# A change to a kernel

A Trainium2 kernel in Tile. Each change is traced through the code before it is run; then its result is given, and at the end why.

## The inputs

From the reference program:

~~~python
D_MODEL = 1024
BATCH = 1
SEQ = 256
DEPTH = 1
CHUNK = 64
Q_BLOCK = 2 * CHUNK
HEAD_DIM = 64
CONV_CH = 256
CONV_W = 3
SB_HEADS = 6
FOX_HEADS = 6
SB_DIM = SB_HEADS * HEAD_DIM
FOX_DIM = FOX_HEADS * HEAD_DIM
D_MIX = CONV_CH + SB_DIM + FOX_DIM
D_IN = 3 * CONV_CH + 3 * SB_DIM + 3 * FOX_DIM + FOX_HEADS
N_MOD = 6
N_EXPERTS = 32
TOP_K = 4
D_EXPERT = D_MODEL
SWIGLU_ALPHA = 1.702
SWIGLU_LIMIT = 7.0
EPS = 1e-6
kernel_name = 'hybrid_conv_stickbreak_fox_moe_adaln'
_drawn_inputs = setup_inputs
def setup_inputs(seed: int = 0) -> dict:
    key = jax.random.key(seed)
    ks = jax.random.split(key, 24)
    nrm = jax.random.normal
    f32 = jnp.float32
    L, D, E = DEPTH, D_MODEL, N_EXPERTS
    return {
        'x': nrm(ks[0], (BATCH, SEQ, D), f32),
        'c': nrm(ks[1], (BATCH, D), f32),
        'norm1_g': 1.0 + 0.05 * nrm(ks[2], (L, D), f32),
        'w_ada': 0.5 * D ** -0.5 * nrm(ks[3], (L, D, N_MOD * D), f32),
        'b_ada': 0.02 * nrm(ks[4], (L, N_MOD * D), f32),
        'w_in': D ** -0.5 * nrm(ks[5], (L, D, D_IN), f32),
        'conv_w': CONV_W ** -0.5 * nrm(ks[6], (L, CONV_W, CONV_CH), f32),
        'sb_q_g': 1.0 + 0.05 * nrm(ks[7], (L, HEAD_DIM), f32),
        'sb_k_g': 1.0 + 0.05 * nrm(ks[8], (L, HEAD_DIM), f32),
        'fox_q_g': 1.0 + 0.05 * nrm(ks[9], (L, HEAD_DIM), f32),
        'fox_k_g': 1.0 + 0.05 * nrm(ks[10], (L, HEAD_DIM), f32),
        'fox_f_b': 2.0 + 0.5 * nrm(ks[11], (L, FOX_HEADS), f32),
        'out_norm_g': 1.0 + 0.05 * nrm(ks[12], (L, D_MIX), f32),
        'w_out': D_MIX ** -0.5 * nrm(ks[13], (L, D_MIX, D), f32),
        'norm2_g': 1.0 + 0.05 * nrm(ks[14], (L, D), f32),
        'router_w': D ** -0.5 * nrm(ks[15], (L, D, E), f32),
        'router_b': 0.01 * nrm(ks[16], (L, E), f32),
        'w_mlp1': D ** -0.5 * nrm(ks[17], (L, E, D, 2 * D_EXPERT), f32),
        'b_mlp1': 0.01 * nrm(ks[18], (L, E, 2 * D_EXPERT), f32),
        'w_mlp2': D_EXPERT ** -0.5 * nrm(ks[19], (L, E, D_EXPERT, D), f32),
        'b_mlp2': 0.01 * nrm(ks[20], (L, E, D), f32),
    }
def setup_inputs(seed=0):
    import zlib
    import numpy as np
    out = dict(_drawn_inputs(seed))
    spreads = {}
    factors = {'sb_q_g': 5.896,
     'sb_k_g': 6.644,
     'fox_q_g': 6.262,
     'fox_k_g': 5.046,
     'router_b': 3.484,
     'b_mlp1': 28.214,
     'b_mlp2': 34.867}
    for name, (base, spread) in spreads.items():
        noise = np.random.default_rng([zlib.crc32(name.encode()), seed]).standard_normal(out[name].shape)
        drawn = base * np.exp(spread * noise) if base else spread * noise
        out[name] = __import__('jax').numpy.asarray(drawn.astype(out[name].dtype))
    for name, factor in factors.items():
        out[name] = (out[name] * factor).astype(out[name].dtype)
    return out
~~~

## The kernel

This version passes the check below. Parts that the changes do not touch are left out, as marked.

~~~python
from contextlib import ExitStack
import concourse.bass as bass
import concourse.tile as tile
from concourse import mybir
from concourse.masks import make_identity
from concourse._compat import with_exitstack
F32 = mybir.dt.float32
F32R = mybir.dt.float32r
BF16 = mybir.dt.bfloat16
I32 = mybir.dt.int32
U32 = mybir.dt.uint32
AF = mybir.ActivationFunctionType
ALU = mybir.AluOpType
AX = mybir.AxisListType
PSUM = bass.MemoryType.PSUM
P = 128
D = 1024
KD = D // P
S = 256
NT = S // P
NE = 32
TOPK = 4
HD = 64
EPS = 1e-6
BIG = -1.0e30
CH = 2048
KINDS = {"l": 5, "h": 8, "x": 2, "c": 3}
RING = "xcclhhhhhhcxhhllll"
CAP = 64
MORE = ((64, 32), (96, 64), (160, 64), (224, 32))
C_C, C_N1, C_N2, C_ON, C_CW, C_G = 0, 8, 16, 24, 32, 38
C_FB, C_RB, C_BC = 42, 48, 80
NP1 = 128
NB = 3 * D
def bcast(ap, n):
    return ap.rearrange("p (a o) -> p a o", o=1).to_broadcast([ap.shape[0], ap.shape[1], n])
@with_exitstack
def trunk(ctx: ExitStack, tc: tile.TileContext, x_d, p1_d, p2_d, be_d, ada_d, win_d, wout_d, w1_d, w2_d, out_d):
    nc = tc.nc
    const = ctx.enter_context(tc.tile_pool(name="const", bufs=1))
    ring = ctx.enter_context(tc.tile_pool(name="ring", bufs=2))
    tmp = ctx.enter_context(tc.tile_pool(name="tmp", bufs=2))
    sm = ctx.enter_context(tc.tile_pool(name="sm", bufs=2))
    psA = ctx.enter_context(tc.tile_pool(name="psA", bufs=2, space=PSUM))
    psB = ctx.enter_context(tc.tile_pool(name="psB", bufs=2, space=PSUM))
    def big(kind, name):
        return ring.tile([P, CH], F32, tag=kind, bufs=KINDS[kind], name=name)
    def t4(name):
        return tmp.tile([P, 1024], F32, tag="t4", bufs=1, name=name)
    def t2k(name, dtype=F32):
        return tmp.tile([P, 512], dtype, tag="t2", name=name)
    def t4o(name):
        return tmp.tile([P, 1024], F32, tag="o", name=name)
    def t1k(name):
        return sm.tile([P, 256], F32, tag="aT", bufs=4, name=name)
    def pa(name):
        return psA.tile([P, 2, 512], F32, tag="A", name=name)
    def pj(name):
        return psB.tile([P, 512], F32, tag="J", name=name)
    def pb(name):
        return psB.tile([P, 512], F32, tag="B", name=name)
    def mm(out, lhsT, rhs, start, stop):
        nc.tensor.matmul(out, lhsT, rhs, start=start, stop=stop, skip_group_check=True)
    def mm3(out, lhsT, rhs, start, stop):
        for i, j in ((0, 0), (0, 1), (1, 0)):
            mm(out, lhsT[i].bitcast(F32R), rhs[j].bitcast(F32R), start and i + j == 0, stop and i == 1)
    def load(src, name, p=P):
        t = big("l", name)[0:p, 0:src.shape[1]]
        nc.sync.dma_start(t, src)
        return t
    def split(t, name):
        hi, lo = big("h", f"{name}h"), big("h", f"{name}l")
        nc.scalar.copy(hi.bitcast(F32R), t)
        nc.vector.tensor_tensor(lo.bitcast(F32R), t, hi, op=ALU.subtract)
        return hi, lo
    def view(pair, pattern, **kw):
        return tuple(t.rearrange(pattern, **kw) for t in pair)
    nc.scalar.preload_act_table_set("natural_log_exp_and_others")
    p1 = const.tile([P, NP1], F32, name="p1")
    nc.scalar.dma_start(p1, p1_d)
    xr = const.tile([P, NT, D], F32, name="xr")
    nc.sync.dma_start(xr, x_d.rearrange("(t p) d -> p t d", p=P))
    fw, ba, rw = (t1k(n) for n in ("fw", "ba", "rw"))
    for i, t in enumerate((fw, ba, rw)):
        nc.scalar.dma_start(t, p2_d[i])
    ident = const.tile([P, P], F32, name="ident")
    make_identity(nc, ident)
    ident3 = const.tile([3 * NE, NE], BF16, name="ident3")
    for i in range(3):
        r = slice(i * NE, (i + 1) * NE)
        nc.vector.tensor_copy(ident3[r, :], ident[r, r])
    ones = const.tile([P, P], F32, name="ones")
    nc.vector.memset(ones, 1.0)
    masks = big("c", "masks").rearrange("p (n c) -> p n c", c=P)
    nones, LT, NGE, zero, BD = (masks[:, i, :] for i in range(5))
    ONGT = masks[:, 5:7, :]
    NSB = masks[:, 7:10, :]
    NFX = masks[:, 10:13, :]
    nc.vector.memset(nones, -1.0)
    nc.vector.memset(zero, 0.0)
    def keep(out, src, fill, sign, op):
        nc.gpsimd.affine_select(out=out, in_=src, compare_op=op, fill=fill, base=0,
                                pattern=[[-sign, P]], channel_multiplier=sign)
    LE = const.tile([P, P], F32, name="LE")
    keep(LE, ones, 0.0, -1, ALU.is_ge)
    keep(LT, ones, 0.0, -1, ALU.is_gt)
    keep(NGE, nones, 0.0, 1, ALU.is_ge)
    nc.vector.memset(ONGT[:, 0, :], 1.0)
    keep(ONGT[:, 1, :], ones, 0.0, 1, ALU.is_gt)
    GT = ONGT[:, 1, :]
    for t, sign, op in ((NSB, -1, ALU.is_gt), (NFX, 1, ALU.is_ge)):
        nc.vector.memset(t[:, 1, :], 0.0)
        for b in (0, 2):
            keep(t[:, b, :], zero, BIG, sign, op)
# ... lines 115 to 117 left out
    SEL = const.tile([P, 1], F32, name="SEL")
    nc.vector.memset(SEL, 0.0)
    for j in range(4):
        nc.vector.memset(SEL[32 * j:32 * j + 1, :], 1.0)
    SELE = const.tile([P, NE], F32, name="SELE")
    for j in range(4):
        r = slice(32 * j, 32 * j + 32)
        nc.vector.tensor_copy(SELE[r, :], ident[r, r])
    SEL6 = SELE[:, 0:6]
    slots = const.tile([P, S], F32, name="slots")
    iote = const.tile([P, NE], F32, name="iote")
    for t, base in ((slots, 1), (iote, 0)):
        n = t.shape[1]
        ints = t2k(f"iota{base}", I32)[:, 0:n]
        nc.gpsimd.iota(ints, pattern=[[1, n]], base=base, channel_multiplier=0)
        nc.vector.tensor_copy(t, ints)
    epsc = const.tile([P, 1], F32, name="epsc")
    nc.vector.memset(epsc, EPS)
    def rsqrt_mean(out, in_, n):
        nc.scalar.activation(out, in_, AF.Ln, scale=1.0 / n, bias=epsc)
        nc.scalar.activation(out, out, AF.Exp, scale=-0.5)
    hT2 = tuple(big("c", f"hT{i}").rearrange("p (k s) -> p k s", k=KD) for i in "hl")
    ada, win, wout, raw = {}, {}, {}, {}
    order = "a0 a4 w0 a1 a5 w6 a2 a6 w1 w7 a3 a7 w2 w3 a8 a12 w4 a9 a16 w5 a10 a13 w8 a11 a17 w9 a14 a18 w10 a15 a19 w11 a20 a21 a22 a23 b0 b1 o0 o1 o2 o3"
    for one in order.split():
        kind, c = one[0], int(one[1:])
        if kind == "b":
            raw[c] = load(be_d[:, 2 * D * c:min(NB, 2 * D * c + 2 * D)], one, 3 * NE)
        else:
            tiles, src = {"a": (ada, ada_d), "w": (win, win_d), "o": (wout, wout_d)}[kind]
            tiles[c] = load(src[c], one)
    silu = const.tile([P, KD], F32, name="silu")
    nc.scalar.activation(silu, p1[:, C_C:C_C + KD], AF.Exp, scale=-1.0)
    nc.vector.tensor_scalar(silu, silu, 1.0, None, op0=ALU.add)
    nc.vector.reciprocal(silu, silu)
    nc.vector.tensor_mul(silu, silu, p1[:, C_C:C_C + KD])
    def ada_pe(c, ps):
        w = ada[c].rearrange("p (k n) -> p k n", k=KD)
        for h in range(2):
            for j in range(4):
                k = 2 * j + h
                mm(ps[32 * j:32 * j + 32, :], silu[:, k:k + 1].to_broadcast([P, 32]), w[:, k, :], h == 0, h == 1)
    def ada_dve(c):
        w = ada[c].rearrange("p (k n) -> p k n", k=KD)
        part = sm.tile([P, 256], F32, tag="partp", bufs=3, name=f"part{c}")
        nc.vector.tensor_scalar(part, w[:, 0], silu[:, 0:1], None, op0=ALU.mult)
        for k in range(1, KD):
            nc.vector.scalar_tensor_tensor(part, w[:, k], silu[:, k:k + 1], part, op0=ALU.mult, op1=ALU.add)
        return part
    def ada_cols(m, c, cols, ps, part, add):
        for j in range(2):
            mm(ps[:, j:j + 1], part[:, j * P:(j + 1) * P], add, True, True)
        b = C_BC + 8 * m + 2 * c
        nc.vector.tensor_tensor(cols[:, 2 * c:2 * c + 2], ps, p1[:, b:b + 2], op=ALU.add)
    def one_plus(s, gain, c):
        cs = slice(2 * c, 2 * c + 2)
        nc.vector.scalar_tensor_tensor(s[:, cs], s[:, cs], 1.0, p1[:, gain + 2 * c:gain + 2 * c + 2],
                                       op0=ALU.add, op1=ALU.mult)
    xn = big("x", "xn").rearrange("p (t d) -> p t d", t=NT)
    hT = big("x", "hT").rearrange("p (k s) -> p k s", k=KD)
    for t in range(NT):
        ss = sm.tile([P, 1], F32, tag="ss", name=f"n1ss{t}")
        nc.scalar.activation(t4(f"n1j{t}"), xr[:, t, :], AF.Square, accum_out=ss)
        rsqrt_mean(ss, ss, D)
        nc.vector.tensor_scalar(xn[:, t, :], xr[:, t, :], ss, None, op0=ALU.mult)
    t1 = const.tile([P, KD], F32, name="t1")
    s1 = const.tile([P, KD], F32, name="s1")
    def modulation1(c, fill):
        tr = pb(f"hTps{c}").rearrange("p (k s) -> p k s", k=2)
        for i in range(2):
            for t in range(NT):
                k = 2 * c + i
                nc.tensor.transpose(tr[:, i, t * P:(t + 1) * P], xn[:, t, k * P:(k + 1) * P], ident)
        ps = pa(f"adaps{c}")[:, :, 0:256]
        part = t2k(f"part{c}").rearrange("p (m n) -> p m n", m=2)
# ... lines 193 to 195 left out
        fill()
        ac = pb(f"ac{c}")
        for m, cols in ((0, t1), (1, s1)):
            ada_cols(m, c, cols, ac[:, 2 * m:2 * m + 2], part[:, m, :], SEL)
        one_plus(s1, C_N1, c)
        for i in range(2):
            k = 2 * c + i
            nc.vector.tensor_scalar(hT[:, k, :], tr[:, i, :], s1[:, k:k + 1], t1[:, k:k + 1], op0=ALU.mult, op1=ALU.add)
            nc.scalar.copy(hT2[0][:, k, :].bitcast(F32R), hT[:, k, :])
            nc.vector.tensor_tensor(hT2[1][:, k, :].bitcast(F32R), hT[:, k, :], hT2[0][:, k, :], op=ALU.subtract)
    gains = const.tile([P, 4], F32, name="gains")
    nc.vector.tensor_copy(gains, p1[:, C_G:C_G + 4])
    for j in (0, 2):
        nc.vector.tensor_scalar(gains[:, j:j + 1], p1[:, C_G + j:C_G + j + 1], HD ** -0.5, None, op0=ALU.mult)
    class Proj:
        def __init__(self, c, ps=None):
            self.c, self.ps = c, pj(f"pr{c}") if ps is None else ps
            self.w = view(split(win[c], f"win{c}"), "p (k n) -> p k n", k=KD)
            self.k = 0
        def steps(self, n=KD):
            a, b = (hT2, self.w) if 6 <= self.c <= 8 else (self.w, hT2)
            for k in range(self.k, self.k + n):
                for j in range(2):
                    mm3(self.ps[:, j * S:(j + 1) * S], [x[:, k, j * P:(j + 1) * P] for x in a], [x[:, k, :] for x in b],
                        k == 0 and j == 0, k == KD - 1)
            self.k += n
            return self.ps
    def proj(c):
        return Proj(c).steps()
    def v_cols(ps, c):
        at = (c - 6) * S
        nc.scalar.copy(v[:, :, at:at + S], ps.rearrange("p (t n) -> p t n", t=NT))
    def qk_norm(ps, i):
        sq = t2k(f"qksq{i}")
        nc.scalar.activation(sq, ps, AF.Square)
        ps2 = pb(f"qkss{i}")
        mm(ps2, BD, sq, True, True)
        rsqrt_mean(sq, ps2, HD)
        mixer, pair = i // 3, i % 3
        for j in range(2):
            nc.vector.scalar_tensor_tensor(qk[mixer][:, 2 * pair + j, :], ps[:, j * S:(j + 1) * S],
                                           gains[:, 2 * mixer + j:2 * mixer + j + 1],
                                           sq[:, j * S:(j + 1) * S], op0=ALU.mult, op1=ALU.mult)
    def two(t):
        return t[:, 0:768].rearrange("p (h s) -> p h s", h=2), t[:, 1024:1792].rearrange("p (h s) -> p h s", h=2)
    def sb_scores(pair):
        q, k = qk[0][:, 2 * pair, :], qk[0][:, 2 * pair + 1, :]
        ps = pa(f"sb{pair}")
# ... lines 244 to 260 left out
    def sb_weights(ps, e, r):
        for j in range(2):
            mm(ps[:, j, 0:384], NGE, r[:, j, :], False, False)
            mm(ps[:, j, P:S], nones, r[:, j, 256:384], False, True)
        for j in range(2):
            nc.vector.tensor_tensor(e[:, j, :], ps[:, j, 0:384], NSB.rearrange("p b s -> p (b s)"), op=ALU.add)
        nc.scalar.activation(e, e, AF.Exp)
        return e
    def values(w, chunk):
        ps = pb(f"pv{chunk}")
        head = 2 * (chunk - 2)
        for t in range(NT):
            for j in range(2):
                o = ps[64 * j:64 * j + 64, 0:256] if t == 0 else ps[64 * j:64 * j + 64, P:S]
                rhs = w[:, j, 0:256] if t == 0 else w[:, j, 256:384]
                mm(o, v[:, t, (head + j) * HD:(head + j + 1) * HD], rhs, t == 0, t == 1)
        sq = t4o(f"hn{chunk}")
        nc.scalar.copy(sq[:, 512:512 + S], ps[:, 0:S])
        nc.scalar.activation(sq[:, 0:S], sq[:, 512:512 + S], AF.Square)
        return sq
    def head_norm(sq, chunk):
        ps = pb(f"hnps{chunk}")
        mm(ps[:, 0:S], BD, sq[:, 0:S], True, True)
        rsqrt_mean(sq[:, 256:256 + S], ps[:, 0:S], HD)
        nc.vector.scalar_tensor_tensor(yT[:, chunk, :], sq[:, 512:512 + S], p1[:, C_ON + chunk:C_ON + chunk + 1],
                                       sq[:, 256:256 + S], op0=ALU.mult, op1=ALU.mult)
    logf = const.tile([P, NT, 6], F32, name="logf")
    def forget_gate():
        ps = pb("flog")
        for h in range(2):
            for j in range(4):
                k = 2 * j + h
                mm(ps[32 * j:32 * j + 32, :S], fw[:, 32 * k:32 * k + 32], hT[:, k, :], h == 0, h == 1)
        part = sm.tile([P, 256], F32, tag="part", name="flogp")
        nc.scalar.copy(part, ps[:, :S])
        ps = pb("flogt")
        for t in range(NT):
            mm(ps[:, 8 * t:8 * t + 6], part[:, t * P:(t + 1) * P], SEL6, True, True)
        f = sm.tile([P, NT, 6], F32, tag="f", name="f")
        g = sm.tile([P, NT, 6], F32, tag="f", name="g")
        nc.vector.tensor_tensor(f, ps[:, 0:16].rearrange("p (t n) -> p t n", t=NT)[:, :, 0:6],
                                p1[:, C_FB:C_FB + 6].rearrange("p (o n) -> p o n", o=1).to_broadcast([P, NT, 6]),
                                op=ALU.add)
        nc.scalar.activation(g, f, AF.Abs)
        nc.scalar.activation(g, g, AF.Exp, scale=-1.0)
        nc.scalar.activation(g, g, AF.Ln, bias=1.0)
        nc.vector.scalar_tensor_tensor(logf, f, 0.0, g, op0=ALU.min, op1=ALU.subtract)
    def fox_scores(pair):
# ... lines 309 to 315 left out
        ps = pa(f"fx{pair}")
# ... lines 317 to 328 left out
        st = sm.tile([P, 2, 3, 2], F32, tag="st", name=f"st{pair}")
# ... lines 330 to 341 left out
    def fox_weights(tt, w, pair):
        ps = pa(f"fxT{pair}")
        wT = tt[:, 0:768].rearrange("p (h s) -> p h s", h=2)
        for j in range(2):
            for b in range(3):
                nc.tensor.transpose(ps[:, j, b * P:(b + 1) * P], w[:, j, b * P:(b + 1) * P], ident)
        nc.scalar.copy(wT, ps[:, :, 0:384])
        return wT
    def conv_taps(ps, b):
        tt = t4o(f"cvt{b}")
        nc.scalar.copy(tt[:, 0:S], ps[:, 0:S])
        vp = tt[:, 256:256 + S + 2]
        nc.vector.memset(vp[:, 0:2], 0.0)
        nc.vector.tensor_mul(vp[:, 2:], tt[:, 0:S], ps[:, S:2 * S])
        cw = p1[:, C_CW + 3 * b:C_CW + 3 * b + 3]
        y = sm.tile([P, S], F32, tag="part", name=f"cy{b}")
        nc.vector.tensor_scalar(y, vp[:, 0:S], cw[:, 0:1], None, op0=ALU.mult)
        nc.vector.scalar_tensor_tensor(y, vp[:, 1:S + 1], cw[:, 1:2], y, op0=ALU.mult, op1=ALU.add)
        nc.vector.scalar_tensor_tensor(y, vp[:, 2:S + 2], cw[:, 2:3], y, op0=ALU.mult, op1=ALU.add)
        return y
    def conv_out(ps, y, b):
        sq = t4o(f"hn{b}")
        nc.vector.tensor_mul(sq[:, 512:512 + S], y, ps[:, b * S:(b + 1) * S])
        nc.scalar.activation(sq[:, 0:S], sq[:, 512:512 + S], AF.Square)
        return sq
    g1 = sm.tile([P, D], F32, tag="xg", bufs=1, name="g1")
    g2 = const.tile([P, 512], F32, name="g2")
    g2q = const.tile([P, 256], F32, name="g2q")
    t2 = const.tile([P, KD], F32, name="t2")
    s2 = const.tile([P, KD], F32, name="s2")
    parts = {}
    def rows(m, c):
        ps = pb(f"adaps{m}{c}")[:, 0:256]
        ada_pe(4 * m + c, ps)
        parts[m, c] = sm.tile([P, 256], F32, tag="part", name=f"part{m}{c}")
        nc.scalar.copy(parts[m, c], ps)
    def gate_row(m, c):
        ps = pb(f"row{m}{c}")[:, 0:256]
        row = c if m == 2 else 4 + c
        mm(ps, SEL.to_broadcast([P, P]), parts.pop((m, c)), True, False)
        mm(ps, ident[:, row:row + 1].to_broadcast([P, P]), ba, False, True)
        if m == 2:
            nc.scalar.copy(g1[:, 256 * c:256 * c + 256], ps)
        else:
            r = slice(0, 64) if c < 2 else slice(64, 128)
            nc.scalar.copy(g2[r, 256 * (c % 2):256 * (c % 2) + 256], ps[r, :])
            nc.scalar.copy(g2q[32 * c:32 * c + 32, :], ps[32 * c:32 * c + 32, :])
    def cols2(m, c):
        parts[m, c] = ada_dve(4 * m + c)
    def mod2(c):
        ps = pb(f"ac2{c}")
        for i, (m, cols) in enumerate(((3, t2), (4, s2))):
            ada_cols(m, c, cols, ps[:, 2 * i:2 * i + 2], parts.pop((m, c)), ones[:, 0:1])
        one_plus(s2, C_N2, c)
    def gated(c):
        for k in range(2):
            wk = wout[c][:, k * D:(k + 1) * D]
            nc.vector.tensor_mul(wk, wk, g1)
        wo[c] = wout[c].rearrange("p (k n) -> p k n", k=2)
    wo = {}
    ops = {}
    def out_proj(t, ks, first=False, last=False, ns=(0, 1)):
        if t not in ops:
            ops[t] = pa(f"op{t}")
        ps = ops[t]
        for i, k in enumerate(ks):
            for n in ns:
                mm(ps[:, n, :], yT[:, k, t * P:(t + 1) * P], wo[k // 2][:, k % 2, n * 512:(n + 1) * 512],
                   first and i == 0, last and i == len(ks) - 1)
    be = const.tile([3 * NE, NB], BF16, name="be")
    def biases(i):
        r = raw[i]
        cs = slice(2 * D * i, 2 * D * i + r.shape[1])
        nc.scalar.copy(be[:, cs], r)
        for p in (2 * NE, NE):
            nc.vector.tensor_tensor(r[0:p], r[0:p], be[0:p, cs], op=ALU.subtract)
            nc.scalar.copy(be[0:p, cs], r[0:p])
    two_ps = pa("pr17")
    ready = [Proj(0)]
    def fill(n):
        for p in ready:
            p.steps(2 * n - p.k)
    modulation1(0, lambda: None)
    modulation1(1, lambda: fill(1))
    ready.append(Proj(6))
    modulation1(2, lambda: fill(2))
    ready += [Proj(1, two_ps[:, 0, :]), Proj(7, two_ps[:, 1, :])]
    modulation1(3, lambda: fill(3))
    qk = [big(k, n).rearrange("p (i s) -> p i s", s=S) for k, n in (("x", "qkSB"), ("h", "qkFX"))]
    v = big("x", "v").rearrange("p (t n) -> p t n", t=NT)
    yT = big("h", "yT").rearrange("p (k s) -> p k s", k=KD)
    for t in (qk[1], yT):
        nc.vector.tensor_copy(t[:, 0, 0:1], ones[:, 0:1])
    for p in (ready[i] for i in (0, 2, 1, 3)):
        p.steps(2)
    forget_gate()
    qk_norm(ready[0].ps, 0)
    v_cols(ready[1].ps, 6)
    qk_norm(ready[2].ps, 1)
    v_cols(ready[3].ps, 7)
    a2 = proj(2)
    s0 = sb_scores(0)
# ... lines 444 to 508 left out
    out_proj(0, (2, 3), first=True)
# ... lines 510 to 514 left out
    xn2 = const.tile([P, NT, D], F32, name="xn2")
    lg = const.tile([P, NT, NE], F32, name="lg")
    top = const.tile([P, NT, 8], F32, name="top")
    idx = const.tile([P, NT, 8], U32, name="idx")
    idf = const.tile([P, NT, 8], F32, name="idf")
    tw = const.tile([P, NT, 8], F32, name="tw")
    rs = const.tile([P, NT, 3], F32, name="rs")
    mask = const.tile([P, NT, NE], F32, name="mask")
    gate = const.tile([P, NT, NE], F32, name="gate")
    ss2 = const.tile([P, NT, 2], F32, name="ss2")
    def residual(t, n):
        cs = slice(512 * n, 512 * n + 512)
        nc.vector.tensor_add(xr[:, t, cs], xr[:, t, cs], ops[t][:, n, :])
        junk = t2k(f"n2j{t}{n}")
        nc.scalar.activation(junk, xr[:, t, cs], AF.Square, accum_out=ss2[:, t, n:n + 1])
    rstd2 = const.tile([P, NT], F32, name="rstd2")
    def norm2(t):
        r = rstd2[:, t:t + 1]
        nc.vector.tensor_add(r, ss2[:, t, 0:1], ss2[:, t, 1:2])
        rsqrt_mean(r, r, D)
        nc.scalar.activation(xn2[:, t, 0:512], xr[:, t, 0:512], AF.Copy, scale=r)
        nc.vector.tensor_scalar(xn2[:, t, 512:D], xr[:, t, 512:D], r, None, op0=ALU.mult)
    h2T = {}
    def turned2(t):
        h2T[t] = t4o(f"h2T{t}").rearrange("p (k s) -> p k s", k=KD)
        for b in range(2):
            ps = pb(f"h2ps{t}{b}")
            for i in range(4):
                k = 4 * b + i
                nc.tensor.transpose(ps[:, i * P:(i + 1) * P], xr[:, t, k * P:(k + 1) * P], ident)
            o = h2T[t][:, 4 * b:4 * b + 4, :]
            ps = ps.rearrange("p (k s) -> p k s", k=4)
            if b:
                nc.vector.tensor_copy(o, ps)
            else:
                nc.scalar.copy(o, ps)
    def route(t):
        ps = pb(f"lg{t}")
        for h in range(2):
            for j in range(4):
                k = 4 * h + j
                mm(ps[32 * j:32 * j + 32, 0:P], rw[:, NE * k:NE * (k + 1)], h2T[t][:, k, :], h == 0, h == 1)
        part = sm.tile([P, 256], F32, tag="part", name=f"lgp{t}")
        nc.scalar.copy(part[:, 0:P], ps[:, 0:P])
        ps = pb(f"lgt{t}")
        mm(ps[:, 0:NE], part[:, 0:P], SELE, True, True)
        nc.vector.scalar_tensor_tensor(lg[:, t, :], ps[:, 0:NE], rstd2[:, t:t + 1], rc, op0=ALU.mult, op1=ALU.add)
        nc.vector.max(top[:, t, :], lg[:, t, :])
        nc.vector.max_index(idx[:, t, :], top[:, t, :], lg[:, t, :])
        nc.vector.tensor_copy(idf[:, t, :], idx[:, t, :])
        for i in range(TOPK):
            one = idf[:, t, i:i + 1]
            if i == 0:
                nc.vector.tensor_scalar(mask[:, t, :], iote, one, None, op0=ALU.is_equal)
            else:
                nc.vector.scalar_tensor_tensor(mask[:, t, :], iote, one, mask[:, t, :], op0=ALU.is_equal, op1=ALU.add)
    def gates(t):
        nc.vector.tensor_scalar(rs[:, t, 0:1], top[:, t, 0:1], -1.0, None, op0=ALU.mult)
        nc.scalar.activation(tw[:, t, 0:TOPK], top[:, t, 0:TOPK], AF.Exp, bias=rs[:, t, 0:1],
                             accum_out=rs[:, t, 1:2])
        nc.vector.reciprocal(rs[:, t, 2:3], rs[:, t, 1:2])
        nc.vector.tensor_scalar(tw[:, t, 0:TOPK], tw[:, t, 0:TOPK], rs[:, t, 2:3], None, op0=ALU.mult)
        for i in range(TOPK):
            one = idf[:, t, i:i + 1]
            w = tw[:, t, i:i + 1]
            if i == 0:
                nc.vector.tensor_scalar(gate[:, t, :], iote, one, w, op0=ALU.is_equal, op1=ALU.mult)
            else:
                gi = sm.tile([P, NE], F32, tag="gi", name=f"gi{t}{i}")
                nc.vector.tensor_scalar(gi, iote, one, w, op0=ALU.is_equal, op1=ALU.mult)
                nc.vector.tensor_add(gate[:, t, :], gate[:, t, :], gi)
    rc = const.tile([P, NE], F32, name="rc")
    ps = pb("rc")
    for k in range(KD):
        mm(ps[:, 0:NE], t2[:, k:k + 1].to_broadcast([P, P]), rw[:, NE * k:NE * (k + 1)], k == 0, k == KD - 1)
    nc.vector.tensor_tensor(rc, ps[:, 0:NE], p1[:, C_RB:C_RB + NE], op=ALU.add)
    rwk = rw.rearrange("p (k n) -> p k n", k=KD)
    nc.vector.tensor_tensor(rwk, rwk, bcast(s2, NE), op=ALU.mult)
    for n in range(2):
        residual(0, n)
    out_proj(1, range(KD), True, True, (0,))
    turned2(0)
    norm2(0)
    residual(1, 0)
    out_proj(1, range(0, 4), True, False, (1,))
    route(0)
    out_proj(1, range(4, KD), False, True, (1,))
    residual(1, 1)
    turned2(1)
    norm2(1)
    route(1)
    ps = pb("pos")
    mm(ps[:, 0:NE], LE, mask[:, 0, :], True, True)
    mm(ps[:, NE:2 * NE], ones, mask[:, 0, :], True, False)
    mm(ps[:, NE:2 * NE], LE, mask[:, 1, :], False, True)
    pos = const.tile([P, NT, NE], F32, name="pos")
    nc.vector.tensor_tensor(pos, ps[:, 0:NT * NE].rearrange("p (t n) -> p t n", t=NT), mask, op=ALU.mult)
    ps = pb("cnt")
    for t in range(NT):
        mm(ps[0:1, 0:NE], ones[:, 0:1], mask[:, t, :], t == 0, t == NT - 1)
    cnt = const.tile([1, NE], I32, name="cnt")
    kept = {64: 0, 96: 256, 224: 768}
    kept_o = t4o("kept")
    kept_160 = const.tile([P, KD * 64], F32, name="kept_160")
    w1s, w2s = {}, {}
    todo = [(e, i) for e in range(NE) for i in range(12)]
    def prefetch(n):
        for _ in range(min(n, len(todo))):
            e, i = todo.pop(0)
            t = big(RING[(12 * e + i) % len(RING)], f"we{e}_{i}")
            nc.sync.dma_start(t, w1_d[e, i] if i < 8 else w2_d[e, i - 8])
            (w1s if i < 8 else w2s).setdefault(e, []).append(t)
    def onehot(oh, base, m, es):
        for t in range(NT):
            at = slots[:, base:base + m].rearrange("p (o c) -> p o c", o=1).to_broadcast([P, len(es), m])
            nc.vector.tensor_tensor(oh[:, t], at, bcast(pos[:, t, es[0]:es[0] + len(es)], m), op=ALU.is_equal)
    def gather(xg, oh, w, name):
        ps = pa(f"xg{name}").rearrange("p b m -> p (b m)")
        for k in range(KD):
            for t in range(NT):
                mm(ps[:, k * w:(k + 1) * w], xn2[:, t, k * P:(k + 1) * P], oh[:, t].rearrange("p e c -> p (e c)"),
                   t == 0, t == NT - 1)
        for k in range(KD):
            o = xg[:, k].rearrange("p e c -> p (e c)")
            if k % 2:
                nc.vector.tensor_scalar(o, ps[:, k * w:(k + 1) * w], s2[:, k:k + 1], t2[:, k:k + 1],
                                        op0=ALU.mult, op1=ALU.add)
            else:
                nc.scalar.activation(o, ps[:, k * w:(k + 1) * w], AF.Identity, scale=s2[:, k:k + 1], bias=t2[:, k:k + 1])
    def slots_first(sc, og, name):
        ps = pb(f"og{name}")
        for t in range(NT):
            nc.tensor.transpose(ps[:, t * P:(t + 1) * P], og[:, t].rearrange("p e c -> p (e c)"), ident)
        nc.scalar.copy(sc, ps[:, 0:S])
    def inner(x, m):
        c = P // m // 2
        return x.rearrange("p (h s c n) -> p h c s n", h=2, s=2, c=c), c
    def first(e, G, xg, m, name, a=None):
        n = 512 * m // P
        u = pj(f"u{name}")
        jobs = [(ident3[:, e:e + 1].to_broadcast([3 * NE, m]), be[:, G * D:(G + 1) * D])]
        for k in range(KD):
            jobs.append((xg[:, k], w1s[e][4 * G + k // 2][:, k % 2 * D:(k % 2 + 1) * D]))
        for i, (lhsT, w) in enumerate(jobs):
            w, c = inner(w, m)
            for q in range(P // m):
                mm(u[m * q:m * q + m, 0:2 * n].rearrange("p (s n) -> p s n", s=2), lhsT, w[:, q // c, q % c],
                   i == 0, i == KD)
        t = t2k(f"sw{name}")
        gl, sg = t[:, 0:n], t[:, n:2 * n]
        if a is None:
            a = sm.tile([P, 256], F32, tag="partp", bufs=3, name=f"a{name}")
        ln = a[:, 0:n]
        nc.vector.tensor_scalar(gl, u[:, 0:n], 7.0, None, op0=ALU.min)
        nc.scalar.activation(sg, gl, AF.Sigmoid, scale=1.702)
        nc.vector.tensor_scalar(ln, u[:, n:2 * n], 7.0, -7.0, op0=ALU.min, op1=ALU.max)
        nc.vector.scalar_tensor_tensor(ln, ln, 1.0, gl, op0=ALU.add, op1=ALU.mult)
        nc.vector.tensor_mul(ln, ln, sg)
        return ln
    def turned(ln, m, aT, name):
        n = 512 * m // P
        ps = pb(f"aT{name}")
        for j in range(n // P):
            nc.tensor.transpose(ps[:, j * P:(j + 1) * P], ln[:, j * P:(j + 1) * P], ident)
        nc.scalar.copy(aT.rearrange("p j s -> p (j s)"), ps[:, 0:n])
    def second(e, aT, m, name):
        n = D * m // P
        ps = pj(f"o{name}")
        jobs = [(ident3[:, e:e + 1].to_broadcast([3 * NE, m]), be[:, 2 * D:3 * D])]
        for G in range(2):
            for q in range(P // m):
                for j in range(n // 2 // P):
                    k = len(jobs) - 1
                    jobs.append((aT[G][:, j, m * q:m * q + m], w2s[e][k // 2][:, k % 2 * D:(k % 2 + 1) * D]))
        for i, (lhsT, w) in enumerate(jobs):
            for q in range(P // m):
                mm(ps[m * q:m * q + m, 0:n], lhsT, w[:, q * n:(q + 1) * n], i == 0, i == KD)
        return ps[:, 0:n]
    def scatter(o, sc, name):
        for t in range(NT):
            y = pa(f"y{name}_{t}")
            for h in range(2):
                mm(y[:, h, :], sc[:, t * P:(t + 1) * P], o[:, h * 512:h * 512 + 512], True, True)
            nc.vector.tensor_add(xr[:, t, :], xr[:, t, :], y.rearrange("p h m -> p (h m)"))
    def kept_at(base, m):
        t = kept_o[:, kept[base]:kept[base] + KD * m] if base in kept else kept_160
        return t.rearrange("p (g j s) -> p g j s", g=2, s=P)
    def more_first(e, base, m):
        name = f"{e}_{base}"
        ov = t4(f"ov{name}")
        oh = ov[:, 0:NT * m].rearrange("p (t e c) -> p t e c", t=NT, e=1)
        a, xg = ov[:, 128:384], ov[:, 384:384 + KD * m].rearrange("p (k e c) -> p k e c", k=KD, e=1)
        onehot(oh, base, m, [e])
        gather(xg, oh, m, name)
        for G in range(2):
            turned(first(e, G, xg[:, :, 0, :], m, f"{name}_{G}", a), m, kept_at(base, m)[:, G], f"{name}_{G}")
    def more_second(e, base, m):
        name = f"{e}_{base}b"
        n, c = D * m // P, P // m
        ov = t4(f"ov{name}")
        oh = ov[:, 0:NT * m].rearrange("p (t e c) -> p t e c", t=NT, e=1)
        og = ov[:, 128:384].rearrange("p (t e c) -> p t e c", t=NT, e=c)
        sc, o = ov[:, 384:640], ov[:, 0:n]
        onehot(oh, base, m, [e])
        for t in range(NT):
            nc.vector.tensor_scalar(og[:, t], oh[:, t].to_broadcast([P, c, m]), gate[:, t, e:e + 1], None, op0=ALU.mult)
        slots_first(sc, og, name)
        aT = kept_at(base, m)
        nc.vector.tensor_mul(o, second(e, [aT[:, G] for G in range(2)], m, name), g2 if c == 2 else g2q)
        for t in range(NT):
            for i in range(c // 2):
                y = pa(f"y{name}_{t}{i}")
                for h in range(2):
                    r = slice(m * (2 * i + h), m * (2 * i + h) + m)
                    mm(y[:, h, 0:n], sc[r, t * P:(t + 1) * P], o[r, :], True, True)
                x = xr[:, t, 2 * i * n:2 * (i + 1) * n].rearrange("p (h n) -> p h n", h=2)
                nc.vector.tensor_add(x, x, y[:, :, 0:n])
    def if_more(n_e, body, e, blocks=MORE):
        with tc.If(n_e > blocks[0][0]):
            body(e, *blocks[0])
            if blocks[1:]:
                if_more(n_e, body, e, blocks[1:])
    ready = {}
    def prepare(e):
        oh = sm.tile([P, NT, 2, CAP], F32, tag="part", name=f"oh{e}")
        og = sm.tile([P, NT, 2, CAP], F32, tag="partp", bufs=3, name=f"og{e}")
        xg = sm.tile([P, KD, 2, CAP], F32, tag="xg", bufs=1, name=f"xg{e}")
        sc = sm.tile([P, S], F32, tag="sc", name=f"sc{e}")
        if e == 0:
            for t in range(NT):
                gates(t)
        onehot(oh, 0, CAP, [e, e + 1])
        for t in range(NT):
            nc.vector.tensor_tensor(og[:, t], oh[:, t], bcast(gate[:, t, e:e + 2], CAP), op=ALU.mult)
        gather(xg, oh, 2 * CAP, e)
        slots_first(sc, og, e)
        for i in range(2):
            ready[e + i] = xg[:, :, i, :], sc
    prefetch(len(RING))
    prepare(0)
    nc.vector.tensor_copy(cnt, ps[0:1, 0:NE])
    late = None
    for e in range(NE):
        if e:
            prefetch(4)
        xg, sc = ready.pop(e)
        aT = [sm.tile([P, 2, P], F32, tag="aT", bufs=4, name=f"aT{e}_{G}") for G in range(2)]
        a = first(e, 0, xg, CAP, f"{e}_0")
        if late:
            scatter(*late)
        turned(a, CAP, aT[0], f"{e}_0")
        a = first(e, 1, xg, CAP, f"{e}_1")
        if e % 2 and e + 1 < NE:
            prepare(e + 1)
        n_e = nc.values_load(cnt[0:1, e:e + 1], min_val=0, max_val=S)
        if_more(n_e, more_first, e)
        prefetch(8)
        turned(a, CAP, aT[1], f"{e}_1")
        ps = second(e, aT, CAP, str(e))
        if e % 2 == 0:
            o = t4o(f"o{e}")
        for h in range(2):
            r = slice(64 * h, 64 * h + 64)
            nc.vector.tensor_mul(o[64 * (e % 2):64 * (e % 2) + 64, 512 * h:512 * h + 512], ps[r, :], g2[r, :])
        late = (o, sc, str(e)) if e % 2 else None
        if_more(n_e, more_second, e)
        del w1s[e], w2s[e]
    scatter(*late)
    nc.sync.dma_start(out_d.rearrange("(t p) d -> p t d", p=P), xr)
def _layout(inp):
    import numpy as np
    f = {k: np.asarray(v) for k, v in inp.items()}
    def cols(v, n=P):
        return v.reshape(-1, n).T
    def rows(v, n):
        return np.broadcast_to(v.reshape(1, -1), (P, n))
    def pad(v):
        return np.concatenate([v, np.zeros((P - v.shape[0], v.shape[1]), np.float32)], 0)
# ... lines 793 to 796 left out
    p1 = np.concatenate([
        cols(f["c"][0]), cols(f["norm1_g"][0]), cols(f["norm2_g"][0]), cols(f["out_norm_g"][0]),
        f["conv_w"][0].reshape(3, 2, P).transpose(2, 1, 0).reshape(P, 6),
        twice(f["sb_q_g"][0]), twice(f["sb_k_g"][0]), twice(f["fox_q_g"][0]), twice(f["fox_k_g"][0]),
        rows(f["fox_f_b"][0], 6), rows(f["router_b"][0], NE),
        cols(f["b_ada"][0]),
    ], axis=1)
    b1 = f["b_mlp1"][0].reshape(NE, 4, 256, 2).transpose(0, 1, 3, 2).reshape(NE, 2 * D)
    be = np.concatenate([np.concatenate([b1, f["b_mlp2"][0]], axis=1)] * 3)
# ... lines 806 to 816 left out
    win = np.concatenate([w_in[:, a:a + n] for a, n in pick], axis=1)
    def blocks(w, n):
        return w.reshape(KD, P, -1, n).transpose(2, 1, 0, 3).reshape(-1, P, KD * n)
    return {
# ... lines 821 to 826 left out
def kernel(**inputs):
    import numpy as np
    import concourse.bacc as bacc
    from concourse.bass_utils import run_bass_kernel_spmd
    arrays = {f"in_{k}": np.ascontiguousarray(v) for k, v in _layout(inputs).items()}
    nc = bacc.Bacc("TRN2", target_bir_lowering=False, num_devices=1)
    args = [nc.dram_tensor(k, v.shape, mybir.dt.from_np(v.dtype), kind="ExternalInput").ap() for k, v in arrays.items()]
    args.append(nc.dram_tensor("out", (S, D), F32, kind="ExternalOutput").ap())
    with tile.TileContext(nc) as tc:
        trunk(tc, *args)
    r = run_bass_kernel_spmd(nc, [arrays], core_ids=[0])
    return r.results[0]["out"].reshape(1, S, D)
~~~

## The check

Each version is built for the chip and then run in the instruction-level simulator with its race detector on. The run must end, and the outputs must be finite and agree with the reference within bounds. A version can fail by a data race, a semaphore race, a deadlock, NaN or inf, wrong values, a read of memory that it has not written, or a refusal by the build. The simulator fills memory that was never written with NaN and refuses most reads of bytes that still belong to an earlier tile. Tile gives a tile its slot at its first write; tiles of one tag take their slots in the order in which the code first writes them, while other ready work may be reordered; a deadlock over slots is found when the kernel is built.

## Change 1, to the kernel above

~~~diff
--- before.py
+++ after.py
@@ -46,7 +46,7 @@
     def big(kind, name):
         return ring.tile([P, CH], F32, tag=kind, bufs=KINDS[kind], name=name)
     def t4(name):
-        return tmp.tile([P, 1024], F32, tag="t4", bufs=1, name=name)
+        return tmp.tile([P, 1536], F32, tag="t4", bufs=1, name=name)
     def t2k(name, dtype=F32):
         return tmp.tile([P, 512], dtype, tag="t2", name=name)
     def t4o(name):
@@ -89,13 +89,15 @@
     for i in range(3):
         r = slice(i * NE, (i + 1) * NE)
         nc.vector.tensor_copy(ident3[r, :], ident[r, r])
-    ones = const.tile([P, P], F32, name="ones")
-    nc.vector.memset(ones, 1.0)
+    one = const.tile([P, 1], F32, name="one")
+    nc.vector.memset(one, 1.0)
     masks = big("c", "masks").rearrange("p (n c) -> p n c", c=P)
     nones, LT, NGE, zero, BD = (masks[:, i, :] for i in range(5))
     ONGT = masks[:, 5:7, :]
     NSB = masks[:, 7:10, :]
     NFX = masks[:, 10:13, :]
+    ones = ONGT[:, 0, :]
+    nc.vector.memset(ones, 1.0)
     nc.vector.memset(nones, -1.0)
     nc.vector.memset(zero, 0.0)
     def keep(out, src, fill, sign, op):
@@ -105,7 +107,6 @@
     keep(LE, ones, 0.0, -1, ALU.is_ge)
     keep(LT, ones, 0.0, -1, ALU.is_gt)
     keep(NGE, nones, 0.0, 1, ALU.is_ge)
-    nc.vector.memset(ONGT[:, 0, :], 1.0)
     keep(ONGT[:, 1, :], ones, 0.0, 1, ALU.is_gt)
     GT = ONGT[:, 1, :]
     for t, sign, op in ((NSB, -1, ALU.is_gt), (NFX, 1, ALU.is_ge)):
@@ -124,7 +125,7 @@
         r = slice(32 * j, 32 * j + 32)
         nc.vector.tensor_copy(SELE[r, :], ident[r, r])
     SEL6 = SELE[:, 0:6]
-    slots = const.tile([P, S], F32, name="slots")
+    slots = const.tile([P, CAP + 32], F32, name="slots")
     iote = const.tile([P, NE], F32, name="iote")
     for t, base in ((slots, 1), (iote, 0)):
         n = t.shape[1]
@@ -139,13 +140,13 @@
     hT2 = tuple(big("c", f"hT{i}").rearrange("p (k s) -> p k s", k=KD) for i in "hl")
     ada, win, wout, raw = {}, {}, {}, {}
     order = "a0 a4 w0 a1 a5 w6 a2 a6 w1 w7 a3 a7 w2 w3 a8 a12 w4 a9 a16 w5 a10 a13 w8 a11 a17 w9 a14 a18 w10 a15 a19 w11 a20 a21 a22 a23 b0 b1 o0 o1 o2 o3"
-    for one in order.split():
-        kind, c = one[0], int(one[1:])
+    for name in order.split():
+        kind, c = name[0], int(name[1:])
         if kind == "b":
-            raw[c] = load(be_d[:, 2 * D * c:min(NB, 2 * D * c + 2 * D)], one, 3 * NE)
+            raw[c] = load(be_d[:, 2 * D * c:min(NB, 2 * D * c + 2 * D)], name, 3 * NE)
         else:
             tiles, src = {"a": (ada, ada_d), "w": (win, win_d), "o": (wout, wout_d)}[kind]
-            tiles[c] = load(src[c], one)
+            tiles[c] = load(src[c], name)
     silu = const.tile([P, KD], F32, name="silu")
     nc.scalar.activation(silu, p1[:, C_C:C_C + KD], AF.Exp, scale=-1.0)
     nc.vector.tensor_scalar(silu, silu, 1.0, None, op0=ALU.add)
@@ -177,7 +178,7 @@
     hT = big("x", "hT").rearrange("p (k s) -> p k s", k=KD)
     for t in range(NT):
         ss = sm.tile([P, 1], F32, tag="ss", name=f"n1ss{t}")
-        nc.scalar.activation(t4(f"n1j{t}"), xr[:, t, :], AF.Square, accum_out=ss)
+        nc.scalar.activation(t4(f"n1j{t}")[:, 0:D], xr[:, t, :], AF.Square, accum_out=ss)
         rsqrt_mean(ss, ss, D)
         nc.vector.tensor_scalar(xn[:, t, :], xr[:, t, :], ss, None, op0=ALU.mult)
     t1 = const.tile([P, KD], F32, name="t1")
@@ -391,7 +392,7 @@
     def mod2(c):
         ps = pb(f"ac2{c}")
         for i, (m, cols) in enumerate(((3, t2), (4, s2))):
-            ada_cols(m, c, cols, ps[:, 2 * i:2 * i + 2], parts.pop((m, c)), ones[:, 0:1])
+            ada_cols(m, c, cols, ps[:, 2 * i:2 * i + 2], parts.pop((m, c)), one)
         one_plus(s2, C_N2, c)
     def gated(c):
         for k in range(2):
@@ -431,7 +432,7 @@
     v = big("x", "v").rearrange("p (t n) -> p t n", t=NT)
     yT = big("h", "yT").rearrange("p (k s) -> p k s", k=KD)
     for t in (qk[1], yT):
-        nc.vector.tensor_copy(t[:, 0, 0:1], ones[:, 0:1])
+        nc.vector.tensor_copy(t[:, 0, 0:1], one)
     for p in (ready[i] for i in (0, 2, 1, 3)):
         p.steps(2)
     forget_gate()
@@ -563,11 +564,11 @@
         nc.vector.max_index(idx[:, t, :], top[:, t, :], lg[:, t, :])
         nc.vector.tensor_copy(idf[:, t, :], idx[:, t, :])
         for i in range(TOPK):
-            one = idf[:, t, i:i + 1]
+            which = idf[:, t, i:i + 1]
             if i == 0:
-                nc.vector.tensor_scalar(mask[:, t, :], iote, one, None, op0=ALU.is_equal)
+                nc.vector.tensor_scalar(mask[:, t, :], iote, which, None, op0=ALU.is_equal)
             else:
-                nc.vector.scalar_tensor_tensor(mask[:, t, :], iote, one, mask[:, t, :], op0=ALU.is_equal, op1=ALU.add)
+                nc.vector.scalar_tensor_tensor(mask[:, t, :], iote, which, mask[:, t, :], op0=ALU.is_equal, op1=ALU.add)
     def gates(t):
         nc.vector.tensor_scalar(rs[:, t, 0:1], top[:, t, 0:1], -1.0, None, op0=ALU.mult)
         nc.scalar.activation(tw[:, t, 0:TOPK], top[:, t, 0:TOPK], AF.Exp, bias=rs[:, t, 0:1],
@@ -575,13 +576,13 @@
         nc.vector.reciprocal(rs[:, t, 2:3], rs[:, t, 1:2])
         nc.vector.tensor_scalar(tw[:, t, 0:TOPK], tw[:, t, 0:TOPK], rs[:, t, 2:3], None, op0=ALU.mult)
         for i in range(TOPK):
-            one = idf[:, t, i:i + 1]
+            which = idf[:, t, i:i + 1]
             w = tw[:, t, i:i + 1]
             if i == 0:
-                nc.vector.tensor_scalar(gate[:, t, :], iote, one, w, op0=ALU.is_equal, op1=ALU.mult)
+                nc.vector.tensor_scalar(gate[:, t, :], iote, which, w, op0=ALU.is_equal, op1=ALU.mult)
             else:
                 gi = sm.tile([P, NE], F32, tag="gi", name=f"gi{t}{i}")
-                nc.vector.tensor_scalar(gi, iote, one, w, op0=ALU.is_equal, op1=ALU.mult)
+                nc.vector.tensor_scalar(gi, iote, which, w, op0=ALU.is_equal, op1=ALU.mult)
                 nc.vector.tensor_add(gate[:, t, :], gate[:, t, :], gi)
     rc = const.tile([P, NE], F32, name="rc")
     ps = pb("rc")
@@ -605,17 +606,14 @@
     route(1)
     ps = pb("pos")
     mm(ps[:, 0:NE], LE, mask[:, 0, :], True, True)
-    mm(ps[:, NE:2 * NE], ones, mask[:, 0, :], True, False)
+    mm(ps[:, NE:2 * NE], one.to_broadcast([P, P]), mask[:, 0, :], True, False)
     mm(ps[:, NE:2 * NE], LE, mask[:, 1, :], False, True)
     pos = const.tile([P, NT, NE], F32, name="pos")
     nc.vector.tensor_tensor(pos, ps[:, 0:NT * NE].rearrange("p (t n) -> p t n", t=NT), mask, op=ALU.mult)
     ps = pb("cnt")
     for t in range(NT):
-        mm(ps[0:1, 0:NE], ones[:, 0:1], mask[:, t, :], t == 0, t == NT - 1)
+        mm(ps[0:1, 0:NE], one, mask[:, t, :], t == 0, t == NT - 1)
     cnt = const.tile([1, NE], I32, name="cnt")
-    kept = {64: 0, 96: 256, 224: 768}
-    kept_o = t4o("kept")
-    kept_160 = const.tile([P, KD * 64], F32, name="kept_160")
     w1s, w2s = {}, {}
     todo = [(e, i) for e in range(NE) for i in range(12)]
     def prefetch(n):
@@ -624,7 +622,7 @@
             t = big(RING[(12 * e + i) % len(RING)], f"we{e}_{i}")
             nc.sync.dma_start(t, w1_d[e, i] if i < 8 else w2_d[e, i - 8])
             (w1s if i < 8 else w2s).setdefault(e, []).append(t)
-    def onehot(oh, base, m, es):
+    def onehot(oh, base, m, es, pos):
         for t in range(NT):
             at = slots[:, base:base + m].rearrange("p (o c) -> p o c", o=1).to_broadcast([P, len(es), m])
             nc.vector.tensor_tensor(oh[:, t], at, bcast(pos[:, t, es[0]:es[0] + len(es)], m), op=ALU.is_equal)
@@ -696,30 +694,41 @@
             for h in range(2):
                 mm(y[:, h, :], sc[:, t * P:(t + 1) * P], o[:, h * 512:h * 512 + 512], True, True)
             nc.vector.tensor_add(xr[:, t, :], xr[:, t, :], y.rearrange("p h m -> p (h m)"))
-    def kept_at(base, m):
-        t = kept_o[:, kept[base]:kept[base] + KD * m] if base in kept else kept_160
-        return t.rearrange("p (g j s) -> p g j s", g=2, s=P)
-    def more_first(e, base, m):
+    def gather32(xg, oh, name):
+        ps = pb(f"xg{name}")[:, 0:256]
+        for t in range(NT):
+            x = xn2[:, t, :].rearrange("p (k q i) -> p q k i", k=KD, q=4)
+            for q in range(4):
+                mm(ps[32 * q:32 * q + 32, :].rearrange("p (k i) -> p k i", k=KD), oh[:, t], x[:, q], t == 0, t == 1)
+        nc.vector.transpose(xg.rearrange("p k c -> p (k c)"), ps)
+        nc.vector.tensor_tensor(xg, xg, bcast(s2, 32), op=ALU.mult)
+        nc.vector.tensor_tensor(xg, xg, bcast(t2, 32), op=ALU.add)
+    def more(e, base, m):
         name = f"{e}_{base}"
-        ov = t4(f"ov{name}")
-        oh = ov[:, 0:NT * m].rearrange("p (t e c) -> p t e c", t=NT, e=1)
-        a, xg = ov[:, 128:384], ov[:, 384:384 + KD * m].rearrange("p (k e c) -> p k e c", k=KD, e=1)
-        onehot(oh, base, m, [e])
-        gather(xg, oh, m, name)
-        for G in range(2):
-            turned(first(e, G, xg[:, :, 0, :], m, f"{name}_{G}", a), m, kept_at(base, m)[:, G], f"{name}_{G}")
-    def more_second(e, base, m):
-        name = f"{e}_{base}b"
         n, c = D * m // P, P // m
         ov = t4(f"ov{name}")
-        oh = ov[:, 0:NT * m].rearrange("p (t e c) -> p t e c", t=NT, e=1)
-        og = ov[:, 128:384].rearrange("p (t e c) -> p t e c", t=NT, e=c)
-        sc, o = ov[:, 384:640], ov[:, 0:n]
-        onehot(oh, base, m, [e])
+        a, sc = ov[:, 0:256], ov[:, 256:512]
+        xg = ov[:, 512:512 + KD * m].rearrange("p (k c) -> p k c", k=KD)
+        aT = ov[:, 1024:1024 + KD * m].rearrange("p (g j s) -> p g j s", g=2, s=P)
+        og = ov[:, 1024:1280].rearrange("p (t e c) -> p t e c", t=NT, e=c)
+        if base == CAP:
+            oh = ready[e][2]
+        else:
+            oh = ov[:, 0:NT * m].rearrange("p (t e c) -> p t e c", t=NT, e=1)
+            past = sm.tile([P, NT, 1], F32, tag="past", bufs=1, name=f"past{name}")
+            nc.vector.tensor_scalar(past, pos[:, :, e:e + 1], float(base), None, op0=ALU.subtract)
+            onehot(oh, 0, m, [0], past)
+            oh = oh[:, :, 0, :]
+        if m == 32:
+            gather32(xg, oh, name)
+        else:
+            gather(xg.rearrange("p k (e c) -> p k e c", e=1), oh.rearrange("p t (e c) -> p t e c", e=1), m, name)
         for t in range(NT):
-            nc.vector.tensor_scalar(og[:, t], oh[:, t].to_broadcast([P, c, m]), gate[:, t, e:e + 1], None, op0=ALU.mult)
+            nc.vector.tensor_scalar(og[:, t], oh[:, t:t + 1, :].to_broadcast([P, c, m]), gate[:, t, e:e + 1], None, op0=ALU.mult)
         slots_first(sc, og, name)
-        aT = kept_at(base, m)
+        for G in range(2):
+            turned(first(e, G, xg, m, f"{name}_{G}", a), m, aT[:, G], f"{name}_{G}")
+        o = ov[:, 512:512 + n]
         nc.vector.tensor_mul(o, second(e, [aT[:, G] for G in range(2)], m, name), g2 if c == 2 else g2q)
         for t in range(NT):
             for i in range(c // 2):
@@ -729,27 +738,29 @@
                     mm(y[:, h, 0:n], sc[r, t * P:(t + 1) * P], o[r, :], True, True)
                 x = xr[:, t, 2 * i * n:2 * (i + 1) * n].rearrange("p (h n) -> p h n", h=2)
                 nc.vector.tensor_add(x, x, y[:, :, 0:n])
-    def if_more(n_e, body, e, blocks=MORE):
+    def if_more(n_e, e, blocks=MORE):
         with tc.If(n_e > blocks[0][0]):
-            body(e, *blocks[0])
+            more(e, *blocks[0])
             if blocks[1:]:
-                if_more(n_e, body, e, blocks[1:])
+                if_more(n_e, e, blocks[1:])
     ready = {}
     def prepare(e):
         oh = sm.tile([P, NT, 2, CAP], F32, tag="part", name=f"oh{e}")
         og = sm.tile([P, NT, 2, CAP], F32, tag="partp", bufs=3, name=f"og{e}")
         xg = sm.tile([P, KD, 2, CAP], F32, tag="xg", bufs=1, name=f"xg{e}")
         sc = sm.tile([P, S], F32, tag="sc", name=f"sc{e}")
+        ox = sm.tile([P, NT, 2, 32], F32, tag="ox", name=f"ox{e}")
         if e == 0:
             for t in range(NT):
                 gates(t)
-        onehot(oh, 0, CAP, [e, e + 1])
+        onehot(oh, 0, CAP, [e, e + 1], pos)
+        onehot(ox, CAP, 32, [e, e + 1], pos)
         for t in range(NT):
             nc.vector.tensor_tensor(og[:, t], oh[:, t], bcast(gate[:, t, e:e + 2], CAP), op=ALU.mult)
         gather(xg, oh, 2 * CAP, e)
         slots_first(sc, og, e)
         for i in range(2):
-            ready[e + i] = xg[:, :, i, :], sc
+            ready[e + i] = xg[:, :, i, :], sc, ox[:, :, i, :]
     prefetch(len(RING))
     prepare(0)
     nc.vector.tensor_copy(cnt, ps[0:1, 0:NE])
@@ -757,7 +768,7 @@
     for e in range(NE):
         if e:
             prefetch(4)
-        xg, sc = ready.pop(e)
+        xg, sc, _ = ready[e]
         aT = [sm.tile([P, 2, P], F32, tag="aT", bufs=4, name=f"aT{e}_{G}") for G in range(2)]
         a = first(e, 0, xg, CAP, f"{e}_0")
         if late:
@@ -767,7 +778,7 @@
         if e % 2 and e + 1 < NE:
             prepare(e + 1)
         n_e = nc.values_load(cnt[0:1, e:e + 1], min_val=0, max_val=S)
-        if_more(n_e, more_first, e)
+        if_more(n_e, e)
         prefetch(8)
         turned(a, CAP, aT[1], f"{e}_1")
         ps = second(e, aT, CAP, str(e))
@@ -777,7 +788,6 @@
             r = slice(64 * h, 64 * h + 64)
             nc.vector.tensor_mul(o[64 * (e % 2):64 * (e % 2) + 64, 512 * h:512 * h + 512], ps[r, :], g2[r, :])
         late = (o, sc, str(e)) if e % 2 else None
-        if_more(n_e, more_second, e)
         del w1s[e], w2s[e]
     scatter(*late)
     nc.sync.dma_start(out_d.rearrange("(t p) d -> p t d", p=P), xr)
~~~

### Trace

1. The diff in order.
 - `t4` widens from 1024 to 1536 columns (tag "t4", one slot).
 - The const `ones` is replaced by `one` [P,1]; `ones` becomes `ONGT[:, 0, :]` inside ring tile `masks` (tag "c"), with its memset moved earlier.
 - `slots` shrinks to 96 columns. The load loop's variable becomes `name`. `n1j` is sliced to D.
 - `mod2`, the `qk[1]`/`yT` touch, the `pos` and `cnt` matmuls take `one`; `route` and `gates` rename a local to `which`.
 - `kept`, `kept_o`, `kept_160` go. `onehot` takes `pos`.
 - `gather32` is new (tag "B", DVE transpose). `more` merges the two bodies with a new `ov` layout and tag "past".
 - `prepare` adds `ox` (tag "ox", two slots); `ready` holds triples and is not popped; one `if_more` per expert remains.

2. Does every read of `ones` follow its memset and precede the loss of its slot? `nc.vector.memset(ones, 1.0)` comes before `keep(LE, ones, ...)`, `keep(LT, ones, ...)` and `keep(ONGT[:, 1, :], ones, ...)`. `LE` is const. The late printed reads (`mod2`, `pos`, `cnt`) now name `one`, a const tile filled once. The prefetch's first "c" load, RING index 1, comes after all of them. Lines 115 to 117 and 444 to 508 are left out, so no claim is made about reads there.

3. Does anything rebind `one`? The load loop uses `name`, and `route` and `gates` use `which`. `one_plus` is another name. In the `pos` matmul, `one.to_broadcast([P, P])` gives K=128, M=128 of ones, and `cnt` gets `one` with M=1. Both operands have the former values. The trunk-level `name` is shadowed by parameters in the helpers.

4. Space per partition: t4 +2048, ox 2·2·2·32·4/2 per slot = 512 B, two slots +1024, past and one about +64 with padding; minus ones 512, slots 640, kept_160 2048. Net is about −64 bytes, so no growth. PSUM tags are unchanged: A takes 4 banks, J 2, B 2.

5. Do the slot numbers still match with 96 columns? `onehot(oh, 0, CAP, ...)` reads slots 0:64 = 1..64; `ox` reads 64:96 = 65..96. For base 96, `past` = pos − 96 is compared with 1..64, so pos 97..160; base 160 gives 161..224; base 224 with m=32 gives 225..256. An unrouted token has pos 0, so past is negative and matches nothing. `past[:, t, 0:1]` goes through `bcast` to [P,1,m], equal to `oh[:, t]`. All in bounds.

6. Layout of `ov` for m=64: oh 0:128, a 0:256, sc 256:512, xg 512:1024, og 1024:1280, aT 1024:1536, o 512:1024. Order: gather reads oh; og is built from oh; `slots_first` reads og into sc; only then does `first` write a over oh and `turned` write aT over og. Is xg dead when o is written? Both `first` calls precede `second`, and o is the output of the multiply on second's result. For m=32: xg 512:768, aT 1024:1280, o 512:768, oh 0:64. Overlaps are within one tile, and Tile orders them by access. Every byte read is written in the same body: sc receives 256 columns, and aT receives n columns for each G (256 or 128), exactly `KD * m` in all.

7. `gather32`: for q=0..3, x[:, q] is [P,8,32] with element xn2[s, 128k+32q+i]. The output ps[32q:32q+32] holds slot c at partition 32q+c, column 32k+i. Matmul start at t=0 is per q; could one q's start clear another's bits? In the Trainium skill (PSUM page) the zero region is the bank times the written quadrants; the four q occupy four different quadrants, so each t=1 adds onto its own t=0. All 128×256 elements are written before the DVE reads.

8. Does the transpose give gather's layout? The Trainium skill (VectorE page) gives independent 32×32 block transposes. Block (q,k): out[32q+i, 32k+c] = in[32q+c, 32k+i] = feature 128k+32q+i of slot c. Hence xg[p,k,c] with p=32q+i, the layout `first` reads as `xg[:, k]`. Input is fp32 in PSUM, output fp32 in SBUF, sizes 128 and 256 multiples of 32; the skill does not state a dtype restriction for this instruction. The following multiply by `bcast(s2, 32)` and add of `bcast(t2, 32)` give x·s2+t2, as the wide gather does. s2 and t2 are complete by then; `rc` reads t2 and `rwk` reads s2 earlier.

9. Shapes in `more`: with base 64, oh is `ox[:, :, i, :]`, [P,2,32]; otherwise `oh[:, :, 0, :]` is [P,2,m]. `oh[:, t:t + 1, :].to_broadcast([P, c, m])` matches og[:, t] of [P,c,m], c=4 or 2. The m=64 gather gets [P,8,1,64] and [P,2,1,64]; its columns reach 8·64=512, one bank.

10. Are the w2 tiles loaded before the merged body's `second`? Before the If of e=0, 18 loads are queued, and 12 are needed. At e=1: 18+8+4=30 against 24. At e=15: 18+12·15=198 against 192. At e=31 all 384 are queued, and 384 are needed. So `w2s[e]` has four entries each time.

11. Do those loads wait on anything later? The four loads at the top of e replace the w2 tiles of e−1, last read in second(e−1), earlier in code. `prefetch(8)` replaces w1 of e, last read in the If just before it. Ring counts are x 2, c 3, l 5, h 8, equal to KINDS, so no load needs a slot held by a later reader.

12. Life of `ox`: at e=1 `prepare(2)` writes the second slot while the If of e=1 still reads ox0. ox4 is written at e=3, after ox0's last read. At e=29 `prepare(30)` likewise alternates, and at e=31 none is made. Unpopped Python references add no device reads.

13. Other slots across the If: main `a` is one of three "partp" tiles, and the body passes its own a, so it takes none. `aT[1]` is first written after the If. Inside, B tiles are consumed one at a time; J tiles and A tiles too. Without `kept_o`, both "o" slots rotate for `o{e}`: o0 is read by the scatter at e=2 before o2 is written. `late` is None at even e, and the sc pair alternates as before. "past" has one slot, and each use ends before the nested body starts.

14. Additions to xr by `more` and by `scatter` touch the same tile and are ordered by Tile; moving the extra term earlier changes only fp32 rounding. g2 and g2q are written in the gate phase, and their row ranges match m=64 and m=32.

15. Forecast: no fault found. The riskiest new access is the block transpose from PSUM into `xg`, closed by the index match of `x[:, q]` into `ps[32 * q:32 * q + 32, :]`; next is the earlier read of `w2s[e]`, closed by the 18+12e count. Residual doubt lies in the builder's rules for the transpose and in the left-out uses of `ones`.

Verdict before the run: it passes the check (chance of passing: 84 in 100).

### Result

The version passed the check.

## Why change 1 passed

A near version deadlocked:

~~~text
DeadlockException: Deadlock detected!
Tile ox4_4144 (needed by I-4147, InstTensorTensor from kernel.py::627) is waiting for a slot of tag 'ox' of pool 'sm' (bufs=2); all of that tag's slots are held by ox0_1864, ox2_2693.
Tile oh8_7042 (needed by I-7047, InstTensorTensor from kernel.py::627) is waiting for a slot of tag 'part' of pool 'sm' (bufs=2); all of that tag's slots are held by oh4_4140, oh6_5591.
Tile ov21_64_2745 (needed by I-2743, BassTileConditionalBlock from kernel.py::741) is waiting for a slot of tag 'o' of pool 'tmp' (bufs=2); only 1 of that tag's slots is held (by o0_2620), but this control-flow block can't start until as many are free as its body uses.
[cut]
~~~

From that version to this one (the hunks that bear on the fault; 14 others are left out):

~~~diff
--- before.py
+++ after.py
@@ -47,5 +47,5 @@
         return ring.tile([P, CH], F32, tag=kind, bufs=KINDS[kind], name=name)
     def t4(name):
-        return tmp.tile([P, 1024], F32, tag="t4", bufs=1, name=name)
+        return tmp.tile([P, 1536], F32, tag="t4", bufs=1, name=name)
     def t2k(name, dtype=F32):
         return tmp.tile([P, 512], dtype, tag="t2", name=name)
@@ -706,14 +707,16 @@
         name = f"{e}_{base}"
         n, c = D * m // P, P // m
-        ov, ov2 = t4(f"ov{name}"), t4o(f"ov2{name}")
-        og = ov[:, 128:384].rearrange("p (t e c) -> p t e c", t=NT, e=c)
-        sc, a = ov[:, 384:640], ov[:, 640:896]
-        xg = ov2[:, 0:KD * m].rearrange("p (k c) -> p k c", k=KD)
-        aT = ov2[:, 512:512 + KD * m].rearrange("p (g j s) -> p g j s", g=2, s=P)
+        ov = t4(f"ov{name}")
+        a, sc = ov[:, 0:256], ov[:, 256:512]
+        xg = ov[:, 512:512 + KD * m].rearrange("p (k c) -> p k c", k=KD)
+        aT = ov[:, 1024:1024 + KD * m].rearrange("p (g j s) -> p g j s", g=2, s=P)
+        og = ov[:, 1024:1280].rearrange("p (t e c) -> p t e c", t=NT, e=c)
         if base == CAP:
             oh = ready[e][2]
         else:
             oh = ov[:, 0:NT * m].rearrange("p (t e c) -> p t e c", t=NT, e=1)
-            onehot(oh, base, m, [e])
+            past = sm.tile([P, NT, 1], F32, tag="past", bufs=1, name=f"past{name}")
+            nc.vector.tensor_scalar(past, pos[:, :, e:e + 1], float(base), None, op0=ALU.subtract)
+            onehot(oh, 0, m, [0], past)
             oh = oh[:, :, 0, :]
         if m == 32:
@@ -723,10 +726,8 @@
         for t in range(NT):
             nc.vector.tensor_scalar(og[:, t], oh[:, t:t + 1, :].to_broadcast([P, c, m]), gate[:, t, e:e + 1], None, op0=ALU.mult)
+        slots_first(sc, og, name)
         for G in range(2):
-            u = first(e, G, xg, m, f"{name}_{G}", a)
-            if G == 0:
-                slots_first(sc, og, name)
-            turned(u, m, aT[:, G], f"{name}_{G}")
-        o = ov2[:, 0:n]
+            turned(first(e, G, xg, m, f"{name}_{G}", a), m, aT[:, G], f"{name}_{G}")
+        o = ov[:, 512:512 + n]
         nc.vector.tensor_mul(o, second(e, [aT[:, G] for G in range(2)], m, name), g2 if c == 2 else g2q)
         for t in range(NT):
~~~

The easiest place to break was the slot use of the `tc.If` body. `o{e}` is created at even e. Its second half is written at e+1 after `if_more(n_e, e)`, and `scatter(*late)` reads it at e+2. So at e=1, `o0` must hold one of the two "o" slots across the whole If.

The near version's body wrote `ov, ov2 = t4(f"ov{name}"), t4o(f"ov2{name}")`, once for each nested block. Its message names `ov21_64` (e=1, base 64) and says the block cannot start until as many "o" slots are free as its body uses, with one held by `o0`. The release of `o0` lies behind that If, so the wait is circular. That rule comes from the message; a need of two slots is likely, since one was free. The waits on "ox" and "part" are likely downstream: `ox0` still has its reader in the blocked If.

This version has `ov = t4(f"ov{name}")` with 1536 columns, and xg, aT and `o = ov[:, 512:512 + n]` all lie inside it. The body takes no "o" slot, and no "t4" tile outside lives across the If. The old kernel was safe because its body sliced `kept_o`, made once outside.

On a chip. No chip run of this version is shown, and a pass in the simulator leaves that open.

The trace in hindsight. Step 13 decided the slot question: both "o" slots serve `o{e}`, and `o0` lives until the scatter at e=2. It did not state that a control-flow block needs its slots free before it starts, nor that `o0` is held across the If of e=1, so the real risk is closed only in part. Step 15 ranked the block transpose as riskiest instead.

Recounted and sound: the net of −64 bytes in step 4, the ranges in steps 5 and 6, and the loads of 30, 198 and 384 in step 10.

The pass settles, for the checker, the transpose from PSUM and the left-out uses of `ones`, which steps 2 and 15 left open.

To carry over. When a body under `tc.If` takes scratch from a rotating tag, count the tag's tiles that live across the block and are released only after it. The block starts only when as many slots are free as its whole body uses, less those that tiles made outside and used in the body already hold.
